# A change to a kernel

A Trainium2 kernel in Tile. Each change is traced through the code before it is run; then its result is given, and at the end why.

## The inputs

From the reference program:

~~~python
D_MODEL = 1024
BATCH = 1
SEQ = 512
DEPTH = 4
N_MIXERS = 4
N_A = (DEPTH + 3) // 4
N_B = (DEPTH + 2) // 4
N_C = (DEPTH + 1) // 4
N_D = DEPTH // 4
HEAD_DIM = 64
NORM_EPS = 1e-5
FFN_HIDDEN = ((8 * D_MODEL + 3 * 256 - 1) // (3 * 256)) * 256
RW_HEADS = D_MODEL // HEAD_DIM
RW_N = HEAD_DIM
RW_DECAY_LORA = 64
RW_AAA_LORA = 64
RW_GATE_LORA = 128
RW_GN_EPS = 64e-5
SW_Q_HEADS = 16
SW_KV_HEADS = 2
SW_GROUP = SW_Q_HEADS // SW_KV_HEADS
SW_WINDOW = 128
SW_BLOCK = 128
ROPE_THETA = 10000.0
SG_CHUNK = 128
SG_WIDTH = 2 * D_MODEL
SG_GROUPS = 16
SG_GROUP_DIM = SG_WIDTH // SG_GROUPS
GLA_HEADS = 4
GLA_DK = D_MODEL // 2
GLA_DV = D_MODEL
GLA_HK = GLA_DK // GLA_HEADS
GLA_HV = GLA_DV // GLA_HEADS
GLA_GATE_LORA = 16
GLA_TAU = 16.0
GLA_CHUNK = 64
kernel_name = 'hybrid_interleaved_rwkv7_swa_sgu_gla'
~~~

The reference program's inputs, by name, type and shape:

~~~text
x: float32 [1, 512, 1024]
positions: int32 [1, 512]
norm_mix: float32 [4, 1024]
norm_ffn: float32 [4, 1024]
ffn_w_in: float32 [4, 1024, 5632]
ffn_w_out: float32 [4, 2816, 1024]
norm_final: float32 [1024]
rw_mu: float32 [1, 6, 1024]
rw_w_rkv: float32 [1, 3, 1024, 1024]
rw_w0: float32 [1, 1024]
rw_w1: float32 [1, 1024, 64]
rw_w2: float32 [1, 64, 1024]
rw_a0: float32 [1, 1024]
rw_a1: float32 [1, 1024, 64]
rw_a2: float32 [1, 64, 1024]
rw_g1: float32 [1, 1024, 128]
rw_g2: float32 [1, 128, 1024]
rw_k_k: float32 [1, 1024]
rw_k_a: float32 [1, 1024]
rw_r_k: float32 [1, 16, 64]
rw_gn_g: float32 [1, 1024]
rw_gn_b: float32 [1, 1024]
rw_w_o: float32 [1, 1024, 1024]
sw_w_qkv: float32 [1, 1024, 1280]
sw_b_qkv: float32 [1, 1280]
sw_sinks: float32 [1, 16]
sw_w_o: float32 [1, 1024, 1024]
sw_b_o: float32 [1, 1024]
sg_w_in: float32 [1, 1024, 4096]
sg_b_in: float32 [1, 4096]
sg_ln_g: float32 [1, 2048]
sg_ln_b: float32 [1, 2048]
sg_w_s: float32 [1, 16, 128, 128]
sg_b_s: float32 [1, 16, 128]
sg_w_o: float32 [1, 2048, 1024]
sg_b_o: float32 [1, 1024]
gla_w_in: float32 [1, 1024, 3088]
gla_w_a2: float32 [1, 16, 512]
gla_b_a: float32 [1, 512]
gla_gn_g: float32 [1, 1024]
gla_w_o: float32 [1, 1024, 1024]
~~~

## The kernel

This version passes the check below. Parts that the changes do not touch are left out, as marked.

~~~python
import bisect
import math
import re
from contextlib import ExitStack
import concourse.bass as bass
import concourse.tile as tile
from concourse import mybir
F32 = mybir.dt.float32
F32R = mybir.dt.float32r
I32 = mybir.dt.int32
AF = mybir.ActivationFunctionType
ALU = mybir.AluOpType
AX = mybir.AxisListType
PSUM = bass.MemoryType.PSUM
P = 128
S = 512
D = 1024
KT = D // P
HID = 2816
HT = HID // P
NB = S // P
EPS = 1e-5
SLOTS = 45
PARTS = ((4, 5), (0, 1), (2, 3))
WIDTHS = (512, 512, 512, 512, 384, 384)
TABLES = {AF.Exp: "exp", AF.Ln: "ln", AF.Sigmoid: "sigmoid", AF.Tanh: "tanh", AF.Silu: "silu", AF.Gelu: "gelu", AF.Sin: "sin"}
ALSO = {"exp": ("tanh",), "sigmoid": ("tanh",), "silu": ("sin", "tanh"), "gelu": ("tanh",)}
ORDERS = "ffppcpqcpqqcopcopcoo", "ppcpqcpqqcopcopcoo", "ppcpcpcopcopcoo", "cccococ"
LOCAL = "qqqqqaqaqaqaoaoooaoaoaoo"
FIRST = "v0v00v0v001v00v0vv"
PAIRED = "00110101010101"
EARLY = (("pa", 1), ("iv", 4), ("ew", 4), ("qk", 4), ("pe", 3))
LATE = (("pr", 1), ("mt", 4), ("tok", 3), ("wu", 2), ("vu", 4), ("out", 5))
VECS = ("norm_mix", "rw_mu", "rw_w0", "rw_a0", "rw_k_k", "rw_k_a", "rw_r_k", "rw_gn_g", "rw_gn_b", "norm_ffn", "sw_b_qkv", "sg_b_u", "gla_b_a",
        "sg_ln_g", "sg_ln_b")
class View:
    def __init__(self, buf, dims, p0, lo, steps):
# ... lines 38 to 52 left out
    def __getitem__(self, key):
        keys = key if isinstance(key, tuple) else (key,)
        dims, p0, lo = [], self.p0, self.lo
        for i, (n, s) in enumerate(self.dims):
            k = keys[i] if i < len(keys) else slice(None)
# ... lines 58 to 65 left out
    def rearrange(self, pattern, **sizes):
        left, right = [[g.strip("()").split() for g in re.findall(r"\([^)]*\)|\S+", x)] for x in pattern.split("->")]
        at = {}
        for g, (n, s) in zip(left, self.dims):
            known = math.prod(sizes.get(w, 1) for w in g)
            for w in reversed(g):
                m = sizes[w] if w in sizes else n // known
                at[w] = (m, s)
                s *= m
        dims = []
        for g in right:
            n, s = at[g[-1]]
            for w in reversed(g[:-1]):
                assert at[w][0] == 1 or at[w][1] == n * s, pattern
                n *= at[w][0]
            dims.append((n, s))
        return self.derive(dims, lambda t: t.rearrange(pattern, **sizes))
    def unsqueeze(self, axis):
        return self.derive(self.dims[:axis] + [(1, 0)] + self.dims[axis:], lambda t: t.unsqueeze(axis))
    def to_broadcast(self, shape):
        return self.derive([(n, s if n == m else 0) for (m, s), n in zip(self.dims, shape)], lambda t: t.to_broadcast(shape))
# ... lines 87 to 101 left out
class Slots:
    SPARE = 1
    def __init__(self, n):
        self.n, self.free, self.bufs = n, [0.0] * n, []
    def profile(self, total):
        import numpy as np
        self.need = np.zeros(total + 1, np.int32)
        for b in self.bufs:
# ... lines 110 to 121 left out
class Pool:
    def __init__(self, prog, name, bufs, kw):
        self.prog, self.name, self.bufs, self.psum = prog, name, bufs, kw.get("space") == PSUM
        self.slots, self.bufs_made = {}, []
        self.tile_pool = None
        def enter():
            self.guard = prog.tc.tile_pool(name=name, bufs=bufs, **kw)
# ... lines 129 to 133 left out
    def tile(self, shape, dtype, name):
        b = Buf(self, shape, dtype, name)
        self.bufs_made.append(b)
        dims, s = [], 1
        for n in reversed(shape[1:]):
            dims.insert(0, (n, s))
# ... lines 140 to 146 stand in the diff
    def __getattr__(self, what):
        return lambda *a, **k: self.prog.record(self, what, a, k)
class Program:
    WINDOW, SLACK, SEM = 700, 200.0, 100.0
    FREE, GAP, TAIL, TURN, ISSUE = 4, 450.0, 150.0, 92.0, 14.0
    NEAR = 80
# ... lines 153 to 156 left out
        self.tensor, self.vector, self.scalar = Engine(self, "PE", nc.tensor), Engine(self, "DVE", nc.vector), Engine(self, "ACT", nc.scalar)
        self.gpsimd, self.sync = Engine(self, "POOL", nc.gpsimd), Engine(self, "SP", nc.sync)
        self.cold, self.warm, self.fills = 0.0, None, 0
        self.turned(P, P, 0.0)
        self.recent, self.armed = [], False
    def pool(self, name, bufs, **kw):
# ... lines 163 to 168 stand in the diff
        return op
    def boundary(self, call, users):
        op = self.add("", call, 0.0, 0.0)
        for u in users:
            op.deps[u] = True
        if self.last:
            op.deps[self.last] = True
        self.last = op
        return op
    def record(self, eng, what, args, kw):
# ... lines 179 to 185 left out
        op = self.add(eng.name, lambda: getattr(eng.target, what)(*map(real, args), **{k: real(a) for k, a in kw.items()}), *self.price(eng.name, what, args, kw))
        if eng.name == "PE":
            tile = lambda n: 32 if n <= 32 else 64 if n <= 64 else P
            op.form = tile(args[1].dims[0][0]), tile(args[1].free())
            op.turn = self.TURN + (0.0 if args[1].dtype == F32R else 0.78 * op.form[1] * (0.55 if what == "transpose" else 1.0))
            op.at = [r * 4 + c for r in range(args[1].p0 // 32, (args[1].p0 + op.form[0]) // 32) for c in range(args[0].p0 // 32, (args[0].p0 + op.form[1]) // 32)]
            n = args[2].free() * (1 if args[2].dtype == F32R else 4) if what == "matmul" else 2 * P
            op.columns = (148 if n == 256 and what == "matmul" else n) * args[1].dims[0][0] / P
        if what == "dma_start":
            op.columns = 4.0 * math.prod(views[0].shape) * (1.85 if "accum_op" in kw else 1.0)
        if what == "activation":
            f = args[2] if len(args) > 2 else kw["func"]
            op.table = TABLES.get(f)
        for v, w in [(v, False) for v in reads] + [(v, True) for v in writes]:
            b = v.buf
            op.deps[b.pool.open] = True
# ... lines 202 to 215 left out
        op.bufs = [b for b in {v.buf: 0 for v in reads + writes}]
        return op
    def price(self, eng, what, args, kw):
        views = [a for a in list(args) + list(kw.values()) if isinstance(a, View)]
        n = max(v.free() for v in views)
        columns = sum(v.free() == 1 and v is not views[0] and n > 1 for v in views)
# ... lines 222 to 244 left out
    def run(self):
        ops, n = self.ops, len(self.ops)
        for op in ops:
            op.wait = len(op.deps)
# ... lines 249 to 255 left out
        dma, table, work = 0.0, None, {}
# ... lines 257 to 260 left out
        while order < n:
# ... lines 262 to 264 left out
            for op in ops[limit:new]:
                if op.wait == 0:
# ... lines 267 to 269 left out
            for e, lst in avail.items():
                cand, floor = None, None
                for i, op in lst:
# ... lines 273 to 301 left out
                    if floor <= now[e] and (e != "PE" or cand[2].form == self.form):
# ... lines 303 to 306 left out
            if best is None:
                raise RuntimeError("no instruction can go on at %d of %d: %s" % (order, n, [(e, len(l)) for e, l in avail.items()]))
            s, i, op, r, e = best
            if e == "PE" and self.warm and op.ready > 0.0:
# ... lines 311 to 314 left out
            if op.table and op.table != table and not (table and op.table in ALSO.get(table, ())):
                table = op.table
            cost = op.cost
            if e == "PE":
                if op.form != self.form:
                    self.turned(*op.form, s)
                    cost += op.turn
                s = max(r, self.issue, *[self.quads[q] for q in op.at])
                self.issue = s + self.ISSUE
                tick = int(s // self.TICK)
                if work.get(tick - 1, 0.0) < self.BUSY:
                    self.cold += cost
# ... lines 327 to 332 stand in the diff
                for q in op.at:
                    self.quads[q] = end
            if op.lat == 2000.0:
                dma = max(dma, s + 1100.0) + max(450.0, op.columns / 333.0)
                fin = dma + 1500.0
            op.end = end
            for b in op.bufs:
                if not b.held:
                    b.pool.slots[b.name].take(b, head)
            op.call()
            op.done = True
            order += 1
            for b in op.bufs:
                b.till = max(b.till, fin if op.lat == 2000.0 else end + 60.0)
# ... lines 347 to 349 left out
            for o in op.outs:
                raw = o.deps[op]
                if o.eng == e and e == "PE":
                    t = s
                elif o.eng == "":
                    t = end
                elif o.eng == e:
                    t = (fin if raw else end) if op.lat != 2000.0 else fin
                else:
                    t = fin if raw else (end + self.SEM if op.lat != 2000.0 else fin)
                o.ready = max(o.ready, t)
                o.wait -= 1
                if o.wait == 0 and o.i < limit:
                    bisect.insort(avail[o.eng], (o.i, o))
        self.time = max(now.values())
    def turned(self, rows, cols, t):
        self.form, self.issue, self.quads = (rows, cols), t, [t] * 16
    def keep_warm(self, now, s, work):
        pool, call, first = self.warm
# ... lines 369 to 387 left out
    def ahead_of_cold(self, now, s, op, work):
        pool, call, first = self.warm
        free = pool.slots["ps"].free
        t, end = max(s, now["PE"]), s + op.cost
# ... lines 392 to 400 left out
        for _ in range(n):
            cost = 224.0 + (self.TURN if self.form != (P, P) else 0.0)
# ... lines 403 to 418 left out
    def count(self, work, span, t, cost, columns):
# ... lines 420 to 423 left out
        part = min(1.0, ((n + 1) * span - t) / cost)
# ... lines 425 to 434 left out
class K:
# ... lines 436 to 439 left out
        self.sm = self.pool("sm", 2)
# ... lines 441 to 456 left out
    def pool(self, name, bufs, es=None, **kw):
# ... lines 458 to 462 left out
    def weight_pools(self, raw, part, es=None, **kw):
# ... lines 464 to 472 left out
    def load_h(self):
# ... lines 474 to 497 left out
    def bank(self):
        return self.ps.tile([P, S], F32, name="ps")
# ... lines 500 to 514 left out
    def mm3(self, out, ah, al, bh, bl, start, stop):
        mm = self.nc.tensor.matmul
        mm(out, ah, bh, start=start, stop=False, skip_group_check=True)
        mm(out, ah, bl, start=False, stop=False, skip_group_check=True)
        mm(out, al, bh, start=False, stop=stop, skip_group_check=True)
# ... lines 520 to 536 left out
        runs = [ks[i:i + 2] for i in range(0, len(ks), 2)]
# ... lines 538 to 556 left out
    def finish(self, half, nh):
# ... lines 558 to 560 left out
        for b in bs:
            sq = self.slot()
# ... lines 563 to 589 left out
    LEFT = {(0, 0): 'x11', (1, 0): 'x12', (1, 1): 'x22', (0, 1): 'x21'}
# ... lines 591 to 612 left out
    def rsqrt(self, y, x):
        nc = self.nc
        n = x.shape[-1]
        t = self.sm.tile([P, 64], F32, name="rs_t")[:, :n]
        nc.vector.tensor_scalar(y.bitcast(I32), x.bitcast(I32), -0.5, float(0x5f3759df), op0=ALU.mult, op1=ALU.add)
        for _ in range(3):
            nc.vector.tensor_mul(t, y, y)
            nc.vector.scalar_tensor_tensor(t, x, -0.5, t, op0=ALU.mult, op1=ALU.mult)
            nc.vector.scalar_tensor_tensor(y, t, 1.5, y, op0=ALU.add, op1=ALU.mult)
    def rcol(self, b0=0, b1=NB):
        nc = self.nc
        ms, col = [self.sm.tile([P, NB], F32, name=n)[:, :b1 - b0] for n in ("ms", "rcol")]
# ... lines 625 to 629 left out
    def token_squares(self):
        nc = self.nc
        ss, ms = self.sm.tile([P, 2 * NB], F32, name="ss2"), self.sm.tile([P, NB], F32, name="ms")
        st, mv = self.lay.tile([P, 2, 6], F32, name="xst"), self.lay.tile([P, 2], F32, name="xmv")
# ... lines 634 to 649 left out
    def rstd(self, ms=None):
        nc = self.nc
        if ms is None:
            col = self.rcol()
        else:
            col = self.sm.tile([P, NB], F32, name="rcol")
# ... lines 656 to 659 left out
        bc = self.slot()
# ... lines 661 to 679 left out
    def ffn(self, i, g_next):
        nc, d = self.nc, self.d
        col = self.rcol()
# ... lines 683 to 687 left out
        for n, part in enumerate(PARTS):
# ... lines 689 to 701 left out
    def left_of(self, q, key):
        at = {v: k for k, v in self.LEFT.items()}
# ... lines 704 to 720 left out
    def seven(self, w, W, x, nsub=4):
# ... lines 722 to 730 left out
        def add(a, q):
            for (k, n), t in zip(us, a):
                nc.gpsimd.dma_start(t, w[q][:, k * W:(k + n) * W], accum_op=ALU.add)
        def mm(key, ps, raw, first, last):
            xs = x(key)
            for u, (k0, n) in enumerate(us):
                hi = self.wh.tile([P, 1024], F32R, name="whi")[:, :n * W]
                lo = self.wl.tile([P, 1024], F32R, name="wlo")[:, :n * W]
                if key in ('s7', 'x22') and n > 1:
                    for k in range(n):
                        c = slice(k * W, (k + 1) * W)
                        self.split(raw[u][:, c], hi[:, c], lo[:, c])
                else:
                    self.split(raw[u], hi, lo)
                for b in range(2):
                    for k in range(n):
                        c = slice(k * W, (k + 1) * W)
                        self.mm3(ps[b], *self.pick(xs, k0 + k, b), hi[:, c], lo[:, c], first and k0 + k == 0, last and k0 + k == nsub - 1)
# ... lines 749 to 775 left out
    def hidden(self, w, W, x, col, neg, gs, kh):
        nc = self.nc
        got, gate = {}, {}
        def copy(ps):
            e = [self.slot()[:, :W] for _ in range(2)]
            for b in range(2):
                nc.scalar.copy(e[b], ps[b])
            return e
# ... lines 784 to 848 left out
    def rwkv(self, g, g_next, slots):
# ... lines 850 to 853 left out
        one = lambda name, dt=F32, w=S: self.rw.tile([P, w], dt, name=name)
        vt = [[one(f"v{b}{c}") for c in range(2)] for b in range(NB)]
        twa, tg = one("twa"), one("tg")
        lp = self.pool("lp", 2, inner)
        keep, sel, rs = one("keep"), one("sel", w=46), one("kkrs", w=NB * 16)
# ... lines 859 to 885 left out
        rf, kf = [[t[:, j * S:(j + 1) * S] for t in [keepers.tile([P, 2 * S], F32, name="rk") for _ in range(KT // 2)] for j in range(2)] for _ in range(2)]
# ... lines 887 to 908 left out
        for n in range(KT):
            sq = tp.tile([P, S], F32, name="t")
            nc.scalar.activation(sq, kf[n], AF.Square, scale=v['rw_k_k'](n))
            o = n // 4 * 2
            nc.tensor.matmul(heads[n % 4 * 32:n % 4 * 32 + 32], sel[:, 14 - o:46 - o], sq, start=n < 4, stop=n >= 4)
        x = [mixed(0, k) for k in range(KT)]
        for n in range(KT):
            self.gemm(d['rw_w_r'][n], x, lambda ps: nc.scalar.copy(rf[n], ps))
            if n == 1:
                hs = tp.tile([P, S], F32, name="t")
                nc.scalar.copy(hs, heads)
# ... lines 920 to 922 left out
                hc = self.sm.tile([P, NB * 16], F32, name="kkss")
                nc.vector.tensor_scalar(hc.rearrange("p (b x) -> p b x", x=4), ps.rearrange("p (b x) -> p b x", x=32)[:, :, :4], 1e-24, None, op0=ALU.max)
                self.rsqrt(rs, hc)
            if n == 0:
                raw, ps = self.wr.tile([P, 1024], F32, name="wraw"), self.bank()
                nc.sync.dma_start(raw, d['rw_wa1'])
                for k in range(KT):
                    for j, c in enumerate((1, 4)):
                        r = slice(j * 64, j * 64 + 64)
                        nc.tensor.matmul(ps[r], raw[:, k * P + j * 64:k * P + j * 64 + 64], blend(c, k), start=k == 0, stop=k == KT - 1, skip_group_check=True)
                nc.scalar.activation(twa[:64], ps[:64], AF.Tanh)
                nc.scalar.activation(twa[64:], ps[64:], AF.Identity)
            if n == 4:
                lora(5, d['rw_g1'], P, tg, AF.Sigmoid)
        x = [mixed(3, k) for k in range(KT)]
        tall.close()
        cp = self.pool("cp", 1, early)
        mk = cp.tile([P, 7 * 64 + 1], F32, name="mk")
        nc.sync.dma_start(mk, d['rw_masks'])
        m = lambda j: mk[:, j * 64:(j + 1) * 64]
        self.mk = dict(prod=mk[:, :2 * P], low=(m(4), m(5)), b16=m(6), odd=mk[:, 7 * 64:])
# ... lines 944 to 952 stand in the diff
        self.pl = {n: self.pool(n, c, early) for n, c in EARLY}
        parts, late, subs = ExitStack(), ExitStack(), []
        self.pl["et"] = self.pl["mt"] = xp
        def ahead(n):
            cs = slice(n * 256, n * 256 + 256)
            wa, g2 = lp.tile([P, 256], F32, name="wa"), lp.tile([P, 256], F32, name="g2")
# ... lines 959 to 961 left out
            half = slice((n % 2) * 256, (n % 2) * 256 + 256)
            sb = dict(n=n, pairs=(2 * n, 2 * n + 1), cs=cs, wa=wa, g2=g2, v=[vt[b][n // 2][:, half] for b in range(NB)])
            subs.append(sb)
            yield from self.rwkv_prepare(sb, rf, kf, twa, keep, sel, rs, ka1)
            yield
        def solve(n):
            sb = subs[n]
            for hf in range(2):
                self.rwkv_products(sb, hf)
                yield
            yield from self.rwkv_inverse(sb)
            self.rwkv_direct(sb)
            yield
        def values():
            for c in range(2):
                yield from self.tok_runs(d['rw_w_v'], c * S, x, lambda b, ps: nc.scalar.copy(vt[b][c], ps))
        def both(n):
            yield from ahead(n)
            yield from solve(n)
        zero, dense, first = both(0), values(), [ahead(n) for n in range(1, 4)] + [iter(())] * 2
# ... lines 982 to 989 left out
        self.pl.update({m: self.pool(m, c, late, side="right") for m, c in LATE})
        oo = []
        for n in range(4):
            sb = subs[n]
            pair = [keepers.tile([P, 2 * S], F32R, name="rk") for _ in range(2)]
# ... lines 995 to 1001 stand in the diff
                for x in g:
                    pass
        self.load_h()
        self.rwkv_out_proj(oo, 0, 2)
        self.rwkv_out_proj(oo, 2, 4)
        self.rwkv_out_proj(oo, 4, 6)
# ... lines 1008 to 1021 left out
        for nh, (hi, lo) in enumerate(last):
            for b in range(NB):
                ps, t, c = self.bank(), slice(b * P, (b + 1) * P), slice(nh * S, nh * S + S)
                for k, (xh, xl) in enumerate(oo[6:]):
                    w = slice(k * S, (k + 1) * S)
# ... lines 1027 to 1031 left out
    def rwkv_out_proj(self, oo, k0, k1):
        nc = self.nc
        for nh in range(2):
            c, w = slice(nh * S, nh * S + S), []
# ... lines 1036 to 1049 left out
    def part(self, name, dt=F32, w=S):
        p = self.pl[name]
        return p.tile([P, w], dt, name="slot" if p is self.big else name)
    def rwkv_prepare(self, sb, rf, kf, twa, keep, sel, rs, ka1):
        nc, v = self.nc, self.v
        C, G = 64, 2
        NC = S // C
        DEC = math.exp(-0.5)
        col = lambda j: slice(j * P, (j + 1) * P)
        sb['pend'] = pend = self.pl["pe"].tile([P, G, NC], F32, name="pend")
        sb['bonus'] = bonus = self.pl["pe"].tile([P, NB, G, 2], F32, name="bonus")
        sb['qk'], sb['kb'], sb['kn'] = [], [], []
        rs3 = rs.rearrange("p (b j) -> p b j", b=NB)
        ew = []
        for i, p in enumerate(sb['pairs']):
            sw, a = self.part("ew"), self.part("ew")
            ew.append((sw, a))
            for t, q, nm in ((sw, slice(0, 64), 'rw_w0'), (a, slice(64, P), 'rw_a0')):
                ps = self.bank()
                nc.tensor.matmul(ps, sb['wa'][q, col(i)], twa[q], start=True, stop=True)
                nc.scalar.activation(t, ps, AF.Sigmoid, bias=v[nm](p))
        for i, p in enumerate(sb['pairs']):
            sw, a = ew[i]
            qk, kb = [self.hp.tile([P, 2 * S], F32, name="h") if sb['n'] == 1 else self.keepers.tile([P, 2 * S], F32, name="rk") if sb['n'] == 2
                      else self.part("qk", w=2 * S) for _ in range(2)]
            sb['qk'].append(qk)
            sb['kb'].append(kb)
            outer = lambda t: t.rearrange("p (b x c) -> p b x c", b=NB, x=4)[:, :, 0:4:3, :]
            inner = lambda t: t.rearrange("p (b x c) -> p b x c", b=NB, x=4)[:, :, 1:3, :]
            nat = lambda t: t.rearrange("p (b x c) -> p b x c", b=NB, x=2)
            e, ei, kk, wide = [self.part("et") for _ in range(4)]
            kn = sw
            nc.vector.tensor_tensor_scan(sw, keep, sw, 0.0, op0=ALU.mult, op1=ALU.add)
            nc.scalar.activation(e, sw, AF.Exp, scale=-DEC)
            nc.scalar.activation(ei, sw, AF.Exp, scale=DEC)
            nc.scalar.copy(wide.rearrange("p (b h d) -> p b h d", b=NB, h=2), rs3[:, :, p % 4 * 4 + p // 4 * 2:p % 4 * 4 + p // 4 * 2 + 2].unsqueeze(3).to_broadcast([P, NB, 2, 64]))
            nc.vector.tensor_copy(pend[:, i, :], self.blocks(e, NC)[:, :, C - 1])
            ps = self.bank()
            for b in range(NB):
                nc.tensor.transpose(ps[:, col(b)], wide[:, col(b)], self.ident)
            nc.vector.scalar_tensor_tensor(kk, kf[p], v['rw_k_k'](p), ps, op0=ALU.mult, op1=ALU.mult)
            nc.vector.tensor_mul(inner(qk)[:, :, :, 1:], nat(kk)[:, :, :, 1:], nat(e)[:, :, :, :C - 1])
            nc.vector.tensor_copy(inner(qk)[:, :, :, 0], nat(kk)[:, :, :, 0])
# ... lines 1093 to 1102 stand in the diff
        for i in range(G):
            for b in range(NB):
                nc.tensor.matmul(ps[b * 32:(b + 1) * 32, :P], sel[:, 14 - 2 * i:46 - 2 * i], sb['kn'][i][:, col(b)], start=i == 0, stop=i == G - 1)
        row = self.part("et")
        nc.scalar.copy(row[:, :P], ps[:, :P])
        ps = self.bank()
        nc.tensor.transpose(ps[:, :P], row[:, :P], self.ident)
        nc.vector.tensor_copy(bonus.rearrange("p b g h -> p b (g h)"), ps[:, :P].rearrange("p (b x) -> p b x", b=NB)[:, :, :4])
    def rwkv_products(self, sb, hf):
        nc, mk = self.nc, self.mk
        two = lambda t: t.rearrange("p (b c) -> p b c", b=2)
        if hf == 0:
            sb['pr'] = self.part("pr" if sb['n'] % 2 else "pa", w=8 * S)
        for i in range(2):
            ps = [self.bank(), self.bank()]
            for c in range(4):
                t = slice((hf * 4 + c) * P, (hf * 4 + c + 1) * P)
# ... lines 1120 to 1127 stand in the diff
    def rwkv_inverse(self, sb):
        nc, mk = self.nc, self.mk
        col = lambda j: slice(j * P, (j + 1) * P)
        zx = self.part("et")
        zx4 = zx.rearrange("p (t x u) -> p t x u", t=16, x=2)
        z = sb['pr']
        z3 = z.rearrange("p (u t) -> p t u", u=16)
        for k in range(4):
            r, o = slice(k * 32, k * 32 + 32), k % 2 * 32 + (P if k < 2 else 64)
            turn = lambda t: t.rearrange("p t u -> p u t")
            nc.scalar.copy(turn(zx4[r, :, 0, :]), turn(z3[r, o:o + 16, :]))
            nc.scalar.activation(turn(zx4[r, :, 1, :]), turn(z3[r, o + 16:o + 32, :]), AF.Identity, scale=mk['odd'][r])
# ... lines 1140 to 1154 stand in the diff
        halves = [(slice(0, 64), j) for j in range(8)], [(slice(64, P), j) for j in range(8)]
        blocks = [x for pair in zip(*halves) for x in pair]
        part = lambda t, r, j: t[r, j * 64:(j + 1) * 64]
        sb['inv'] = [None, None]
        yield
        def invert(k):
            zk = lambda r, j: z[r, k * 2048 + j * 256 + (64 if r.start else P):][:, :64]
            t0, u = self.part("mt"), self.part("mt")
            t5 = t0.rearrange("p (u k x j) -> p u k x j", u=8, k=2, x=2)
            for e in range(2):
                nc.vector.tensor_mul(t5[:, :, e], tu[:, k * 8:k * 8 + 8], b16[:, e].unsqueeze(1).to_broadcast([P, 8, 2, 16]))
            for lv in range(2):
                if lv == 0:
                    nc.vector.transpose(u, t0)
                else:
                    t0 = self.part("mt")
                    nc.vector.transpose(t0, u)
                yield
                ps = self.bank()
                for r, j in blocks:
                    nc.tensor.matmul(part(ps, r, j), zk(r, j), part(t0, r, j), start=True, stop=True)
                q = self.low[lv][k]
                for o in ((0, 32), (0,))[lv]:
                    c = slice(o, o + 16 * (lv + 1))
                    nc.scalar.activation(eight(q)[:, :, c], eight(ps)[:, :, c], AF.Identity, scale=mk['low'][lv][:, o:o + 1])
                yield
                ps = self.bank()
                for r, j in blocks:
                    nc.tensor.matmul(part(ps, r, j), part(q, r, j), part(u, r, j), start=True, stop=True)
                u2 = self.part("iv" if lv else "mt")
                nc.vector.tensor_add(u2, u, ps)
                u = u2
                yield
            sb['inv'][k] = u
        steps = [invert(k) for k in range(2)]
        for i, k in enumerate(PAIRED):
            next(steps[int(k)], None)
            if i % 7 == 6:
                yield
    def rwkv_direct(self, sb):
        nc = self.nc
        for i in range(2):
            ps = [self.bank() for _ in range(2)]
            for bb in range(2):
                kt, tp = self.part("mt"), self.bank()
                for j in range(4):
                    t = (bb * 4 + j) * P
                    nc.tensor.transpose(tp[:, j * P:(j + 1) * P], sb['qk'][i][:, t:t + P], self.ident)
                nc.scalar.copy(kt, tp)
                for b in range(2):
                    for h in range(2):
                        for c, ru in ((0, slice(64, P)), (1, slice(0, 64))):
                            o, j = (b * 2 + c) * P + h * 64, i * 4 + h * 2 + b
                            nc.tensor.matmul(ps[c][h * 64:(h + 1) * 64, (bb * 2 + b) * 64:(bb * 2 + b + 1) * 64], kt[ru, o:o + 64],
                                             sb['inv'][bb][ru, j * 64:(j + 1) * 64], start=True, stop=True)
            inner = sb['qk'][i].rearrange("p (b x c) -> p b x c", b=NB, x=4)
            for c in range(2):
                nc.scalar.copy(inner[:, :, 1 + c, :], ps[c][:, :NB * 64].rearrange("p (b c) -> p b c", b=NB))
    def rwkv_chain(self, sb, tg):
        nc, mk = self.nc, self.mk
        C, G, W = 64, 2, 256
        col = lambda j: slice(j * P, (j + 1) * P)
        hc = lambda i, h: slice(i * P + h * 64, i * P + (h + 1) * 64)
        mm = lambda *a, **k: nc.tensor.matmul(*a, skip_group_check=True, **k)
# ... lines 1219 to 1225 stand in the diff
            pc = lambda i, h, c, q: sb['pr'][:, (b // 2) * 2048 + unit(i, h) * 256 + c * P + q * 64:][:, :64]
            inv = lambda i, h: sb['inv'][b // 2][:, unit(i, h) * 64:(unit(i, h) + 1) * 64]
            ab, xb = self.bank(), self.bank()
            for i, h in heads:
                for c, (rv, ru) in enumerate(halves):
                    mm(ab[ru, hc(i, h)], pc(i, h, c, 1 - c)[rv], sb['v'][b][rv, hc(i, h)], start=i + h == 0, stop=True)
            w1 = self.part("wu", w=W)
            nc.scalar.copy(w1, ab[:, :W])
            for i, h in heads:
                for c, (rv, ru) in enumerate(halves):
                    mm(xb[:, c * W:(c + 1) * W][ru, hc(i, h)], inv(i, h)[ru], w1[ru, hc(i, h)], start=i + h == 0, stop=False)
            tok = self.part("tok")
            ps = self.bank()
            for c in range(2):
                for i in range(G):
                    nc.tensor.transpose(ps[:, col(c * 2 + i)], sb['kb'][i][:, col(b * 2 + c)], self.ident)
            nc.scalar.copy(tok, ps)
            if b % 2 == 0:
                y = self.part("out")
            vus = []
            for c, (rv, ru) in enumerate(halves):
                last = b == NB - 1 and c == 1
                x = xb[:, c * W:(c + 1) * W]
# ... lines 1249 to 1275 stand in the diff
                    mm(xb[rv, hc(i, h)], pc(i, h, c, c), vus[c][:, hc(i, h)], start=False, stop=True)
            nc.scalar.copy(y[:, (b % 2) * W:(b % 2 + 1) * W], xb[:, :W])
# ... lines 1278 to 1303 stand in the diff
                for j in range(2):
                    nc.tensor.transpose(t[:, (i * 2 + j) * P:(i * 2 + j + 1) * P], x[:, j * W + i * P:j * W + (i + 1) * P], self.ident)
        o = self.part("out")
        for i, p in enumerate(sb['pairs']):
            c = slice(i * W, (i + 1) * W)
            nc.tensor.matmul(gt[:, c], sb['g2'][:, i * P:(i + 1) * P], tg[:, hf * W:(hf + 1) * W], start=True, stop=True)
            nc.scalar.activation(o[:, c], yt[:, c], AF.Identity, scale=self.v['rw_gn_g'](p), bias=self.v['rw_gn_b'](p))
        nc.vector.tensor_add(o, o, bt)
        nc.vector.tensor_mul(o, o, gt)
        for i in range(2):
            self.split(o[:, i * W:(i + 1) * W], sb['oo'][i][0][:, hf * W:(hf + 1) * W], sb['oo'][i][1][:, hf * W:(hf + 1) * W])
    def row(self, ap, n=S):
# ... lines 1316 to 1320 left out
    def swa(self, g_next):
# ... lines 1322 to 1333 left out
        def project(n, dst):
            def ev(ps):
                nc.vector.tensor_mul(dst, ps, rbc)
                nc.scalar.activation(dst, dst, AF.Identity, bias=v['sw_b_qkv'](n))
# ... lines 1338 to 1367 left out
        def part(kv):
            for nh in range(2):
                c = slice(nh * S, nh * S + S)
                w = [self.weights(d['sw_w_o'].rearrange("(k p) n -> p k n", p=P)[:, k:k + 2, c], 2, S) for k in (kv * 4, kv * 4 + 2)]
                for b in range(NB):
                    ps, t = self.bank(), slice(b * P, (b + 1) * P)
                    for i in range(4):
                        hi, lo = w[i // 2]
                        self.mm3(ps, oo[kv * 4 + i][0][:, t], oo[kv * 4 + i][1][:, t], hi[:, i % 2, :], lo[:, i % 2, :], i == 0, i == 3)
                    nc.vector.tensor_add(self.h[b][:, c], ps, self.h[b][:, c])
                    if kv and b % 2:
                        self.finish(b // 2, nh)
                    yield
# ... lines 1381 to 1391 left out
    def attend(self, kv, b, q, kd, vt, sink, mask, oo):
# ... lines 1393 to 1398 left out
        mx, nm, sm, se = [self.sm.tile([P, 8], F32, name=n) for n in ("mx", "nm", "smx", "se")]
# ... lines 1400 to 1430 left out
        for kb in range(lo, 2):
# ... lines 1432 to 1444 left out
    def sgu(self, g_next):
# ... lines 1446 to 1451 left out
        for half, nh in ((0, 0), (0, 1), (1, 1)):
# ... lines 1453 to 1461 left out
        col, rbc = self.rstd()
        self.begin(g_next)
        st = self.lay.tile([P, NB, 4, 6], F32, name="st")
# ... lines 1465 to 1468 left out
        def done(t, c):
# ... lines 1470 to 1508 left out
        var = self.lay.tile([P, NB], F32, name="var")
        rs = self.lay.tile([P, NB], F32, name="lrs")
# ... lines 1511 to 1522 left out
        for hf in range(2):
# ... lines 1524 to 1596 left out
    def halves(self, y, gs, kh, half):
        W = y[0].shape[-1]
# ... lines 1599 to 1607 left out
    def gla(self, g_next):
        nc, d, v = self.nc, self.d, self.v
        H, DV, C = 4, 256, 64
        NC = S // C
# ... lines 1612 to 1617 left out
        col, rbc = self.rstd()
# ... lines 1619 to 1622 left out
        for half in range(2):
# ... lines 1624 to 1628 left out
        qk, q, at, kt, ebs = {}, [], [], [], []
# ... lines 1630 to 1674 left out
        for hd in range(H):
# ... lines 1676 to 1683 left out
        for b in range(NB):
            po = [self.bank(), self.bank()]
            ss, rs = self.sm.tile([P, H], F32, name="ss"), self.sm.tile([P, H], F32, name="grs")
# ... lines 1687 to 1715 left out
            for hd in range(H):
                o = po[hd // 2][:, half(hd)]
                sq = self.slot()
# ... lines 1719 to 1733 left out
        two = lambda: [self.slot() for _ in range(2)]
        for name, ps in self.seven(d['gla_w_p'][2], S, x):
            if name in ('m1', 'm5'):
                e = gt[(0, 0) if name == 'm1' else (1, 1)] = two()
                for b in range(2):
                    nc.scalar.copy(e[b], ps[b])
            elif name == 'm4':
                gt[1, 0] = two()
                gate(1, 0, ps, col)
            else:
# ... lines 1744 to 1749 left out
                if name != 'm3':
                    gate(*key, gt[key], neg if key[1] else col)
        self.out_fast(d['gla_w_o'], 4, lambda key: self.left_of(gs, key), True)
    def store(self):
        nc = self.nc
        for half in range(2):
            col = self.rcol(half * 2, half * 2 + 2)
            for j in range(2):
                b = half * 2 + j
                l, r = self.h[b][:, :S], self.h[b][:, S:]
                nc.vector.scalar_tensor_tensor(l, l, col[:, j:j + 1], self.g[0], op0=ALU.mult, op1=ALU.mult)
                nc.scalar.activation(r, r, AF.Identity, scale=col[:, j:j + 1])
                nc.sync.dma_start(self.d['out'][b * P:(b + 1) * P, :], self.h[b])
def consts():
    import numpy as np
    i = np.arange(P)
    freq = (10000.0 ** (-2.0 * (i % 32) / 64)).astype(np.float32).reshape(P, 1)
    s, t = i[:, None], i[None, :]
    s6, t6 = s % 64, t % 64
    even, odd = np.where(t < 64, s6 <= t6, s6 < t6), np.where(t < 64, s6 < t6, s6 <= t6)
    c = t[:, :64]
    low = [(s6 // (2 * m) == c // (2 * m)) & (s6 % (2 * m) >= m) & (c % (2 * m) < m) for m in (16, 32)]
# ... lines 1772 to 1778 stand in the diff
    out, r = {}, 0
    for k in VECS:
        m = n.get(k, 8)
        if r < P < r + m:
            r = P
        out[k] = r, m
        r += m
    return out
def arrays(inputs):
    import numpy as np
    a = {n: np.ascontiguousarray(inputs[n]) for n in _INS}
    a.update(consts())
    def groups(w, n=P):
        k, m = w.shape
        return np.ascontiguousarray(w.reshape(k // P, P, m // n, n).transpose(2, 1, 0, 3)).reshape(m // n, P, k // P * n)
    a['x_t'] = np.ascontiguousarray(a['x'][0].T)
    a['x'] = a['x'][0]
    a['norm_final'] = a['norm_final'].reshape(1, D)
    vecs = np.zeros((2 * P, P), np.float32)
    for n, (r, m) in vec_rows().items():
        src = inputs['sg_b_in'][:, :2048] if n == 'sg_b_u' else inputs[n]
        vecs[r:r + m] = np.asarray(src).reshape(m, P)
    a['vecs'] = vecs
    def quarters(w, rows, cols, W):
        n = rows[1] - rows[0]
        t = [w[r:r + n, c:c + W].reshape(n // P, P, W).transpose(1, 0, 2).reshape(P, -1) for c in cols for r in rows]
        return np.stack(t)
    w_in, w_out = a.pop('ffn_w_in'), a.pop('ffn_w_out')
    starts = [sum(WIDTHS[:j]) for j in range(7)]
    block = lambda w, j: quarters(w, (0, D // 2), (starts[j], HID + starts[j]), WIDTHS[j])
    a['ffn_w_a'] = np.stack([np.stack([block(w, j) for j in range(4)]) for w in w_in])
    a['ffn_w_b'] = np.stack([np.stack([block(w, j) for j in (4, 5)]) for w in w_in])
    part = lambda w, p: quarters(w, (starts[p[0]], starts[p[1]]), (0, S), S)
    a['ffn_o_a'] = np.stack([np.stack([part(w, p) for p in PARTS[1:]]) for w in w_out])
# ... lines 1813 to 1824 left out
    half = (0, D // 2)
# ... lines 1826 to 1848 left out
    for n, st in enumerate(stages):
# ... lines 1850 to 1884 left out
~~~

## The check

Each version is built for the chip and then run in the instruction-level simulator with its race detector on. The run must end, and the outputs must be finite and agree with the reference within bounds. A version can fail by a data race, a semaphore race, a deadlock, NaN or inf, wrong values, a read of memory that it has not written, or a refusal by the build. The simulator fills memory that was never written with NaN and refuses most reads of bytes that still belong to an earlier tile. Tile gives a tile its slot at its first write; tiles of one tag take their slots in the order in which the code first writes them, while other ready work may be reordered; a deadlock over slots is found when the kernel is built. The race detector takes semaphore waits and drains, with what follows from them, as order. Queue order serves between TensorE's matmuls and transposes, except in the row-tile case below; on another engine it does not order a compute instruction's write after an earlier compute instruction's read, whatever the distance. It also counts as data races, when nothing orders them, two engines on one PSUM bank and 32-partition quadrant, reads included; two matmuls from different row tiles of one tiling mode into one bank and quadrant; and two Pool instructions in which different Q7 cores both read or both write the same 16 partitions, the cores being counted from each operand's start partition. A wait on an engine's compute instruction covers its earlier compute instructions. Most reads of SBUF or PSUM bytes last written under another tensor's name are refused, padding included.

## Change 1, to the kernel above

~~~diff
--- before.py
+++ after.py
@@ -140,7 +140,19 @@
             s *= n
         return View(b, [(shape[0], 0)] + dims, 0, 0, ())
 class Op:
-    __slots__ = ("i", "eng", "call", "deps", "outs", "wait", "cost", "lat", "table", "bufs", "ready", "end", "done", "columns", "form", "at", "turn")
+    __slots__ = ("i", "eng", "call", "deps", "outs", "wait", "cost", "lat", "table", "bufs", "ready", "end", "done", "columns", "form", "at", "turn", "start", "crit", "tag")
+import sys as _sys
+def _tag():
+    f=_sys._getframe(2);
+    while f:
+        n=f.f_code.co_name
+        if n.startswith('rwkv_') and 'sb' in f.f_locals:
+            return n[5:]+str(f.f_locals['sb']['n'])
+        if n in ('rwkv_products_of','rwkv_out_proj','rwkv_park'): return 'proj%s'%f.f_locals['k0']
+        if n in ('ffn','swa','sgu','gla','store','load_h','values'): return n
+        if n=='rwkv': return 'rwkv:%d'%(f.f_lineno)
+        f=f.f_back
+    return ''
 class Engine:
     def __init__(self, prog, name, target):
         self.prog, self.name, self.target = prog, name, target
@@ -163,6 +175,7 @@
         return Pool(self, name, bufs, kw)
     def add(self, eng, call, cost, lat):
         op = Op()
+        op.tag = _tag()
         op.i, op.eng, op.call, op.cost, op.lat = len(self.ops), eng, call, cost, lat
         op.deps, op.outs, op.table, op.bufs, op.ready, op.end, op.done = {}, [], None, [], 0.0, 0.0, False
         self.ops.append(op)
@@ -327,6 +340,7 @@
                     cost *= 2
                 self.count(work, self.TICK, s, cost, op.columns)
             end = s + cost
+            op.start = s
             now[e] = max(now[e], end)
             fin = end + op.lat
             if e == "PE":
@@ -944,9 +958,7 @@
         ka1 = cp.tile([P, KT], F32, name="ka1")
         for p in range(KT):
             nc.vector.tensor_scalar(ka1[:, p:p + 1], v['rw_k_a'](p), -1.0, 1.0, op0=ALU.mult, op1=ALU.add)
-        self.st = [[cp.tile([P, 256], F32, name=f"st{c}{j}") for j in range(2)] for c in range(2)]
-        for t in self.st[0] + self.st[1]:
-            nc.gpsimd.memset(t, 0.0)
+        self.st = [[cp.tile([P, P], F32, name=f"st{c}{j}") for j in range(2)] for c in range(2)]
         self.low = [[cp.tile([P, S], F32, name=f"low{lv}{k}") for k in range(2)] for lv in range(2)]
         for t in self.low[0] + self.low[1]:
             nc.gpsimd.memset(t, 0.0)
@@ -995,7 +1007,7 @@
             sb['oo'] = [tuple(t[:, i * S:(i + 1) * S] for t in pair) for i in range(2)]
             oo += sb['oo']
             chain, other = self.rwkv_chain(sb, tg), solve(n + 1) if n < 3 else iter(())
-            out = (self.rwkv_out(sb, hf, sb['y'][hf], tg) for hf in range(2))
+            out = self.rwkv_norm(sb, tg, ((0, 1),) if n < 3 else ((0,), (1,)))
             for x in ORDERS[n]:
                 next({'c': chain, 'o': out, 'p': other, 'f': first[n], 'q': first[n + 1]}[x], None)
             for g in (first[n], chain, other, out):
@@ -1093,10 +1105,10 @@
             nc.scalar.activation(kn, a, AF.Identity, scale=v['rw_k_a'](p), bias=ka1[:, p:p + 1])
             nc.vector.tensor_mul(a, a, ei)
             nc.vector.scalar_tensor_tensor(inner(kb), nat(kk), -1.0, nat(a), op0=ALU.mult, op1=ALU.mult)
-            nc.vector.tensor_mul(kn, kn, kf[p])
+            nc.gpsimd.tensor_mul(kn, kn, kf[p])
             nc.vector.tensor_mul(outer(kb), nat(kn), nat(ei))
             nc.vector.scalar_tensor_tensor(kn, rf[p], v['rw_r_k'](p), kn, op0=ALU.mult, op1=ALU.mult)
-            nc.vector.tensor_mul(outer(qk), nat(rf[p]), nat(e))
+            nc.gpsimd.tensor_mul(outer(qk), nat(rf[p]), nat(e))
             sb['kn'].append(kn)
             yield
         ps = self.bank()
@@ -1120,8 +1132,6 @@
                 for h in range(2):
                     q = slice(h * 64, (h + 1) * 64)
                     nc.tensor.matmul(ps[h][:, c * P:(c + 1) * P], sb['kb'][i][q, t], sb['qk'][i][q, t], start=c == 0, stop=True, skip_group_check=True)
-            kb = sb['kb'][i][:, hf * S:(hf + 1) * S].rearrange("p (c x) -> p c x", c=4)
-            nc.vector.tensor_mul(kb, kb, sb['pend'][:, i, hf * 4:hf * 4 + 4].unsqueeze(2).to_broadcast([P, 4, P]))
             for h in range(2):
                 j = hf * 4 + i * 2 + h
                 nc.vector.tensor_mul(two(sb['pr'][:, j * S:(j + 1) * S]), two(ps[h]), mk['prod'].unsqueeze(1).to_broadcast([P, 2, 2 * P]))
@@ -1140,15 +1150,22 @@
         n, tt, tmp = self.part("et"), self.part("et"), self.part("et")
         nc.sync.dma_start(tt, self.d['rw_eye'])
         nc.vector.transpose(n, zx)
-        n2, t4 = n.rearrange("p (t b m) -> p t b m", t=16, b=2), tt.rearrange("p (j b i) -> p b j i", j=16, b=2)
-        n1 = zx[:, :256].rearrange("p (t m) -> p t m", t=16)
+        n2 = n.rearrange("p (t b m) -> p t b m", t=16, b=2)
+        n1, t1, x1 = [t.rearrange("p (t m) -> p t m", m=m) for t, m in ((zx[:, :256], 16), (tt[:, :256], 16), (tt[:, 272:336], 8))]
         nc.vector.tensor_add(n1, n2[:, :, 0, :], n2[:, :, 1, :])
-        for i in range(1, 16):
-            w = tmp[:, :i * i].rearrange("p (j m) -> p j m", j=i)
-            nc.vector.tensor_mul(w, n1[:, i, :i].unsqueeze(1).to_broadcast([P, i, i]), t4[:, 0, :i, :i])
-            nc.vector.tensor_reduce(t4[:, 0, :i, i], w, axis=AX.X, op=ALU.add)
-        nc.scalar.copy(t4[:, 1], t4[:, 0])
-        nc.vector.transpose(n, tt)
+        nq, tq = [t[:, :272].rearrange("p (q x) -> p q x", q=2)[:, :, :P].rearrange("p q (t m) -> p q t m", t=8) for t in (zx, tt)]
+        for i in range(1, 8):
+            w = n[:, :2 * i * i].rearrange("p (q j m) -> p q j m", q=2, j=i)
+            nc.vector.tensor_mul(w, nq[:, :, i, :i].unsqueeze(2).to_broadcast([P, 2, i, i]), tq[:, :, :i, :i])
+            nc.vector.tensor_reduce(tq[:, :, :i, i], w, axis=AX.X, op=ALU.add)
+        w = n.rearrange("p (j i m) -> p j i m", j=8, i=8)
+        eights = [P, 8, 8, 8]
+        nc.vector.tensor_mul(w, n1[:, 8:, :8].unsqueeze(1).to_broadcast(eights), t1[:, :8, :8].unsqueeze(2).to_broadcast(eights))
+        nc.vector.tensor_reduce(x1, w, axis=AX.X, op=ALU.add)
+        nc.vector.tensor_mul(w, t1[:, 8:, 8:].rearrange("p m i -> p i m").unsqueeze(1).to_broadcast(eights), x1.unsqueeze(2).to_broadcast(eights))
+        nc.vector.tensor_reduce(t1[:, :8, 8:], w, axis=AX.X, op=ALU.add)
+        nc.scalar.copy(tmp.rearrange("p (j b i) -> p j b i", j=16, b=2), t1.unsqueeze(2).to_broadcast([P, 16, 2, 16]))
+        nc.vector.transpose(n, tmp)
         tu = n.rearrange("p (j x u) -> p u x j", j=16, x=2)
         b16 = mk['b16'].rearrange("p (k x j) -> p k x j", k=2, x=2)
         eight = lambda t: t.rearrange("p (u c) -> p u c", u=8)
@@ -1219,7 +1236,7 @@
         lo, hi = slice(0, 64), slice(64, P)
         halves = (lo, hi), (hi, lo)
         heads = [(i, h) for i in range(G) for h in range(2)]
-        block = lambda t, h: t.rearrange("p (g x c) -> p g x c", g=G, x=2)[h * 64:(h + 1) * 64, :, h, :]
+        half = lambda i: slice(i * 64, (i + 1) * 64)
         st, sb['y'] = None, []
         for b in range(NB):
             unit = lambda i, h: i * 4 + h * 2 + b % 2
@@ -1249,27 +1266,29 @@
                 vu = self.part("vu", w=W)
                 vus.append(vu)
                 nc.scalar.copy(vu[rv], sb['v'][b][rv])
+                end = lambda i: sb['pend'][:, i, 2 * b + c:2 * b + c + 1]
                 if not last:
-                    pb = self.bank()[:, :W]
+                    pb = self.bank()[:, :P]
                     if st is not None:
-                        sp = self.part("wu", w=W)
+                        sp = self.part("wu", w=W)[:, :P]
                         for i in range(G):
-                            nc.scalar.activation(sp[:, col(i)], st[:, col(i)], AF.Identity, scale=sb['pend'][:, i, 2 * b + c:2 * b + c + 1])
+                            nc.scalar.activation(sp[:, half(i)], st[:, half(i)], AF.Identity, scale=end(i))
                 if st is not None:
                     for i in range(G):
                         q = sb['qk'][i][:, col(b * 2 + c)]
-                        mm(x[ru, col(i)], q[:, ru], st[:, col(i)], start=False, stop=False)
-                        mm(xb[rv, col(i)], q[:, rv], st[:, col(i)], start=c == 1 and i == 0, stop=False)
+                        for h, r in enumerate(halves[0]):
+                            mm(x[ru, hc(i, h)], q[r, ru], st[r, half(i)], start=False, stop=False)
+                            mm(xb[rv, hc(i, h)], q[r, rv], st[r, half(i)], start=c == 1 and i + h == 0, stop=False)
                 nc.scalar.copy(vu[ru], x[ru])
                 if not last:
                     for i, h in heads:
-                        mm(pb[halves[0][h], hc(i, h)], tok[:, hc(c * 2 + i, h)], vu[:, hc(i, h)], start=i == 0, stop=True)
+                        mm(pb[halves[0][h], half(i)], tok[:, hc(c * 2 + i, h)], vu[:, hc(i, h)], start=i == 0, stop=True)
                     ns = self.st[sb['n'] % 2][c]
-                    for h in range(2):
+                    for i in range(G):
                         if st is None:
-                            nc.vector.tensor_copy(block(ns, h), block(pb, h))
+                            nc.vector.tensor_scalar(ns[:, half(i)], pb[:, half(i)], end(i), None, op0=ALU.mult)
                         else:
-                            nc.vector.tensor_add(block(ns, h), block(pb, h), block(sp, h))
+                            nc.vector.scalar_tensor_tensor(ns[:, half(i)], pb[:, half(i)], end(i), sp[:, half(i)], op0=ALU.mult, op1=ALU.add)
                     st = ns
             for i, h in heads:
                 for c, (rv, ru) in enumerate(halves):
@@ -1278,26 +1297,37 @@
             if b % 2:
                 sb['y'].append(y)
             yield
-    def rwkv_out(self, sb, hf, y, tg):
+    def rwkv_norm(self, sb, tg, turns):
         nc = self.nc
-        H, W = 8, 256
+        H = 8
         hd = lambda t: t.rearrange("p (h c) -> p h c", h=H)
-        bc = lambda t, n=H: t.unsqueeze(2).to_broadcast([P, n, 64])
-        mean, var, rs = [self.sm.tile([P, H], F32, name=n) for n in ("gmean", "gvar", "grs8")]
-        sq, bv = self.part("out"), self.part("out")
+        bc = lambda t: t.unsqueeze(2).to_broadcast([P, H, 64])
+        for turn in turns:
+            var, rs = [self.sm.tile([P, 2 * H], F32, name=n)[:, :H * len(turn)] for n in ("gvar", "grs8")]
+            part = lambda t, j: t[:, j * H:(j + 1) * H]
+            for j, hf in enumerate(turn):
+                y, sq, mean = sb['y'][hf], self.part("out"), self.sm.tile([P, H], F32, name="gmean")
+                nc.vector.tensor_reduce(mean, hd(y), axis=AX.X, op=ALU.add)
+                nc.vector.tensor_scalar(mean, mean, 1.0 / 64, None, op0=ALU.mult)
+                nc.gpsimd.tensor_sub(hd(y), hd(y), bc(mean))
+                nc.scalar.activation(sq, y, AF.Square)
+                nc.vector.tensor_reduce(part(var, j), hd(sq), axis=AX.X, op=ALU.add)
+                if hf != turn[-1]:
+                    yield
+            nc.vector.tensor_scalar(var, var, 1.0 / 64, 64e-5, op0=ALU.mult, op1=ALU.add)
+            self.rsqrt(rs, var)
+            for j, hf in enumerate(turn):
+                nc.vector.tensor_mul(hd(sb['y'][hf]), hd(sb['y'][hf]), bc(part(rs, j)))
+                self.rwkv_out(sb, hf, tg)
+            yield
+    def rwkv_out(self, sb, hf, tg):
+        nc, y = self.nc, sb['y'][hf]
+        W = 256
+        bv = self.part("out")
         for j in range(2):
-            b = hf * 2 + j
-            bo = sb['bonus'][:, b].rearrange("p g h -> p (g h)")
             four = lambda t: t.rearrange("p (h c) -> p h c", h=4)
-            nc.gpsimd.tensor_mul(four(bv[:, j * W:(j + 1) * W]), four(sb['v'][b]), bc(bo, 4))
-        nc.vector.tensor_reduce(mean, hd(y), axis=AX.X, op=ALU.add)
-        nc.vector.tensor_scalar(mean, mean, 1.0 / 64, None, op0=ALU.mult)
-        nc.vector.tensor_sub(hd(y), hd(y), bc(mean))
-        nc.scalar.activation(sq, y, AF.Square)
-        nc.vector.tensor_reduce(var, hd(sq), axis=AX.X, op=ALU.add)
-        nc.vector.tensor_scalar(var, var, 1.0 / 64, 64e-5, op0=ALU.mult, op1=ALU.add)
-        self.rsqrt(rs, var)
-        nc.vector.tensor_mul(hd(y), hd(y), bc(rs))
+            bo = sb['bonus'][:, hf * 2 + j].rearrange("p g h -> p (g h)")
+            nc.gpsimd.tensor_mul(four(bv[:, j * W:(j + 1) * W]), four(sb['v'][hf * 2 + j]), bo.unsqueeze(2).to_broadcast([P, 4, 64]))
         yt, bt, gt = [self.bank() for _ in range(3)]
         for t, x in ((yt, y), (bt, bv)):
             for i in range(2):
@@ -1772,7 +1802,7 @@
     masks = [even, odd] + low + [s6 // 16 == c // 16, (s % 32 >= 16)]
     masks = np.concatenate([m.astype(np.float32) for m in masks], axis=1)
     f = np.arange(S)
-    eye = np.broadcast_to((f // 32 == f % 16).astype(np.float32), (P, S)).copy()
+    eye = np.broadcast_to((f // 16 == f % 16).astype(np.float32), (P, S)).copy()
     return {'rw_masks': masks, 'rw_eye': eye, 'rope_freq': freq}
 def vec_rows():
     n = dict(norm_mix=32, rw_mu=48, norm_ffn=32, sw_b_qkv=10, sg_b_u=16, gla_b_a=4, sg_ln_g=16, sg_ln_b=16)
~~~

### Trace

1. The diff, hunk by hunk.
- `Op.__slots__`, `_tag`, `op.tag`, `op.start`: scheduler bookkeeping; no instruction.
- `self.st` shrinks from [128,256] to [128,128]; its GpSimd memsets go.
- `out` becomes the generator `rwkv_norm`, turns `((0, 1),)` for n < 3, `((0,), (1,))` for n = 3.
- `rwkv_prepare`: two `tensor_mul` move from VectorE to GpSimd (`kn`, `outer(qk)`).
- `rwkv_products`: the scaling of `kb` by `pend` goes.
- `rwkv_inverse`: the 16×16 inversion becomes two 8×8 inversions plus a corner block; views on `zx`, `tt`, `n`, `tmp`.
- `rwkv_chain`: state as [128, 2×64]; state matmuls split per head into `x` and `xb`; `pb` 128 wide; `end(i)` applied at evacuation.
- `rwkv_norm`/`rwkv_out`: `gvar`, `grs8` grow to 16 columns; the mean subtraction moves to GpSimd.
- `consts`: `eye` becomes `f // 16 == f % 16`.

2. Bookkeeping. `_tag` walks frames to `rwkv_` functions holding `sb` and reads `sb['n']`, which `dict(n=n, ...)` sets. `start` and `tag` are in `__slots__`. No error arises here.

3. Removed memsets. Is `st` read unwritten? At b=0, c=0 `st is None`, so nothing reads it. `tensor_scalar(ns[:, half(i)], ...)` for i = 0, 1 writes columns 0:64 and 64:128 on all 128 partitions before `st = ns`. `pb` is filled by `mm(pb[halves[0][h], half(i)], ...)` for four (i, h): full coverage. Its flags: i=0 has `start` on partitions 0:64 and 64:128, separate quadrants; i=1 overwrites cleared columns 64:128. `sp[:, :P]` is written in both halves. Closed by these writes.

4. GpSimd moves. `kn`, `kf[p]`, `qk`, `rf[p]`, `e`, `y`, `mean` are all fp32 SBUF tiles starting at partition 0 with 128 partitions, so core k touches partitions 16k..16k+15 in every operand. No PSUM operand. `y` is written by `nc.scalar.copy(y[...], xb[:, :W])` before it is appended. Between the two moved multiplies, VectorE reads and rewrites `kn`; Tile supplies those cross-engine semaphores. Legal, and each core keeps to its own partitions.

5. Decay moved. Before, `kb` columns of chunk hf*4+c were scaled by `pend[:, i, hf*4+c]` after the product matmuls. `tok` is `kb` transposed, so `pb` partitions are key channels h*64+k, the same partitions as `pend`. Chunk index 2b+c equals `col(b * 2 + c)`. Scaling `pb` by `end(i)` equals scaling `kb`. `ns = pb*end + sp`, with `sp = st*end`. One PSUM tensor input only. Values are preserved.

6. Inversion views. `n1` = `zx[:, :256]` as (t,m) at 16t+m. `nq`: q stride 136, t stride 16. q=1 starts at 136 = 16·8+8, element (8,8): the second diagonal block. Highest index 136+127 = 263 < 272, inside `zx`, written in full by the earlier ScalarE copies; used indices stay below 256. `tt` holds the 16×16 identity in its first 256 columns; for f ≥ 256, f//16 ≥ 16, so zeros. At i=1, `w` is 2 wide; at i=7, 98 wide; `n` has already been consumed by `tensor_add`. `x1` = `tt[:, 272:336]`, disjoint from `t1`. With t[j,i] = T[i,j]: x1[j,i] = Σ N21[i,m]·T11[m,j]. The second product takes `t1[8+m, 8+i]` = T22[i,m] times x1[j,m], giving (T22·N21·T11)[i,j] into `t1[j, 8+i]`. That is T21 for T = I + N·T. `tmp` (j,b,i) repeats `t1` over b, the old layout. All patterns have at most three free dims. Correct.

7. Generator counts. n=0: ORDERS has o three times at the end; first `next` handles hf=0 and yields, the second handles hf=1 and both outputs, the third ends. In "ffppcpqcpqqcopcopcoo" there are five c and four o: c's at positions 4, 7, 11, 14, 17, o's at 12, 15, 18, 19. The first o follows three c, so b=1 has appended `y[0]`. The second o follows four c, so b=3 has appended `y[1]`. n=1 and n=2 show the same c/o pattern. n=3, "cccococ": o after three c, o after four c. No index error. Tag "out" has 5 slots: y0, y1, `sq`, then `bv` and `o`; `sq` is released after its reduce, so demand stays within 5. `rs_t` at 16 ≤ 64 columns.

8. State matmuls, operands. `q[r, ru]` has partitions r, `st[r, half(i)]` partitions r. For h=0 r = 0:64, for h=1 r = 64:128. The contraction is now 64, so the tile is 64×64, with the row position taken from the operands' start partition, as the Trainium skill, "TensorE: Matmul & The Clock Gate", states. Before, `q[:, ru]` spanned 128 rows: one row tile.

9. State matmuls, destinations, b=0, c=1 (first trip with `st`): rv = 64:128, ru = 0:64, `x = xb[:, 256:512]`.
- i=0,h=0: rows 0:64 → `x[0:64, 0:64]`, quadrants 0,1; rows 0:64 → `xb[64:128, 0:64]`, quadrants 2,3, `start=True`.
- i=0,h=1: rows 64:128 → `x[0:64, 64:128]`, quadrants 0,1; rows 64:128 → `xb[64:128, 64:128]`, quadrants 2,3.
- i=1 repeats this on columns 128:256.
`x` is a view of `xb`, one `self.bank()` tile. So two 64×64 matmuls from different row tiles write one bank and the same quadrants, two instructions apart.

10. Does anything order them? Their columns are disjoint, and both read `q` and `st`, ready before the first; no data dependency and no other engine's instruction lies between. Tile gives two TensorE instructions queue order only, which does not suffice across row tiles. The Trainium skill, "PSUM — Partial Sum Buffer", states that different row tiles cannot access one bank at once and that software must synchronise them; such writes raised the collision error when measured. `skip_group_check=True` adds no wait. Do the older 64×64 matmuls share this hazard? `mm(ab[ru, ...], pc(...)[rv], ...)` pairs rows lo with quadrants 2,3 and rows hi with 0,1, one row tile per quadrant. `rwkv_products` gives each h its own bank `ps[h]`; `rwkv_direct` gives each c its own bank. The new loop is the first to mix row tiles in one quadrant back to back. The dependency lines of `record` (202 to 215) are left out; the printed scheduler orders PE after PE by issue only (`t = s`). Reordering cannot help, since both row tiles must reach quadrants 0,1 with no wait between them. Data race.

11. Flags there. `start=c == 1 and i + h == 0` fires once, on quadrants 2,3, after `vu[ru]` of c=0 has read `xb[64:128, :256]`; later heads overwrite cleared columns. At b=0, c=0 no state term exists, and `xb[0:64, :256]` has bits cleared by the earlier start, so the final `start=False` overwrites. Values would be right absent the collision.

12. Weighing. Steps 2 to 7 and 11 close on coverage, operands, algebra and generator order; SBUF use shrinks in `cp` and grows by bytes in `sm`, so the build should accept the kernel. The one fault is in steps 9 and 10: matmuls from row tiles 0:64 and 64:128 into one bank and quadrant of `xb`, unordered, met on every schedule at b=0, c=1 of the first `rwkv_chain`. The forecast is a PSUM bank-conflict data race.

Verdict before the run: it fails with a data race (chance of passing: 8 in 100).

### Result

The version failed with a data race.

~~~text
PsumBankConflict: PSUM bank conflict (core 0): PE WRITE(ps_1979) and the earlier PE WRITE(ps_1979) both use PSUM bank 5, partitions 0-31, and nothing orders them: the earlier instruction is PE instruction #1013 and engine PE is only synchronized with PE instructions through #991. PSUM collision: two Tensor Engine matmuls from different row tiles (stationary operands at SBUF partitions 0 and 64, tiling mode 64x64) write the same PSUM bank quadrant (partitions 0-63 and 0-63) without ordering. The PE array runs different row tiles of one tiling mode concurrently; on trn2 this is NRT error 1004 (PSUM_COLLISION) at 4 or more fp32 columns per matmul and silently wrong sums at 1-2 columns.
Prior Instruction I-2090 :  PE Matmult out=[dt.float32@ps_1979_set+256:[[512, 64], [1, 64]]] in=[dt.float32@st00_2036_set:[[128, 64], [1, 64]], dt.float32@qk_1303_set+128:[[1024, 64], [1, 64]]] start_tensor_calc=False stop_tensor_calc=False tile_size=(64, 64) tile_position=(0, 0) 
Current Instruction I-2092 :  PE Matmult out=[dt.float32@ps_1979_set+320:[[512, 64], [1, 64]]] in=[dt.float32@st00_2036_set+8192:[[128, 64], [1, 64]], dt.float32@qk_1303_set+65664:[[1024, 64], [1, 64]]] start_tensor_calc=False stop_tensor_calc=False tile_size=(64, 64) tile_position=(64, 0) 
~~~

## Trying a fix

Steps 9 and 10 found this: I-2090 and I-2092 are the two `x[ru, hc(i, h)]` writes into `ps_1979` columns 256 and 320, row tiles 0 and 64, synchronized only through #991. The repair needs all 128 rows contracted, hence zeros outside each head's block.

~~~diff
--- before.py
+++ after.py
@@ -959,5 +959,7 @@
         for p in range(KT):
             nc.vector.tensor_scalar(ka1[:, p:p + 1], v['rw_k_a'](p), -1.0, 1.0, op0=ALU.mult, op1=ALU.add)
-        self.st = [[cp.tile([P, P], F32, name=f"st{c}{j}") for j in range(2)] for c in range(2)]
+        self.st = [[cp.tile([P, 256], F32, name=f"st{c}{j}") for j in range(2)] for c in range(2)]
+        for t in self.st[0] + self.st[1]:
+            nc.gpsimd.memset(t, 0.0)
         self.low = [[cp.tile([P, S], F32, name=f"low{lv}{k}") for k in range(2)] for lv in range(2)]
         for t in self.low[0] + self.low[1]:
@@ -1271,13 +1273,12 @@
                     pb = self.bank()[:, :P]
                     if st is not None:
-                        sp = self.part("wu", w=W)[:, :P]
+                        sp = self.part("wu", w=W)
                         for i in range(G):
-                            nc.scalar.activation(sp[:, half(i)], st[:, half(i)], AF.Identity, scale=end(i))
+                            nc.scalar.activation(sp[:, col(i)], st[:, col(i)], AF.Identity, scale=end(i))
                 if st is not None:
                     for i in range(G):
                         q = sb['qk'][i][:, col(b * 2 + c)]
-                        for h, r in enumerate(halves[0]):
-                            mm(x[ru, hc(i, h)], q[r, ru], st[r, half(i)], start=False, stop=False)
-                            mm(xb[rv, hc(i, h)], q[r, rv], st[r, half(i)], start=c == 1 and i + h == 0, stop=False)
+                        mm(x[ru, col(i)], q[:, ru], st[:, col(i)], start=False, stop=False)
+                        mm(xb[rv, col(i)], q[:, rv], st[:, col(i)], start=c == 1 and i == 0, stop=False)
                 nc.scalar.copy(vu[ru], x[ru])
                 if not last:
@@ -1285,9 +1286,10 @@
                         mm(pb[halves[0][h], half(i)], tok[:, hc(c * 2 + i, h)], vu[:, hc(i, h)], start=i == 0, stop=True)
                     ns = self.st[sb['n'] % 2][c]
-                    for i in range(G):
+                    for i, h in heads:
+                        r, t = halves[0][h], hc(i, h)
                         if st is None:
-                            nc.vector.tensor_scalar(ns[:, half(i)], pb[:, half(i)], end(i), None, op0=ALU.mult)
+                            nc.vector.tensor_scalar(ns[r, t], pb[r, half(i)], end(i)[r], None, op0=ALU.mult)
                         else:
-                            nc.vector.scalar_tensor_tensor(ns[:, half(i)], pb[:, half(i)], end(i), sp[:, half(i)], op0=ALU.mult, op1=ALU.add)
+                            nc.vector.scalar_tensor_tensor(ns[r, t], pb[r, half(i)], end(i)[r], sp[r, t], op0=ALU.mult, op1=ALU.add)
                     st = ns
             for i, h in heads:
~~~

Each state matmul again reads 128 rows, so no 64-row state tile meets another in `xb`; the zero blocks keep the heads apart. `pb` stays narrow and the decay stays at evacuation. The four state tiles take back 2048 bytes per partition, and `gvar` and `grs8` add 128 at two buffers. That space total is the main risk, beside faults hidden in the later inversion and normalisation code. Passing is likely. Chance of passing: 83 in 100.

The patched version passed the check.

The run confirms that the patched version passes, though not on a chip. The patch cures the fault: the 128-row state matmuls have one row position, and no wait is added. It gives up the narrow state, the dropped memsets and the two-instruction evacuation, now four; narrow `pb` and the moved decay stay. "needs all 128 rows contracted" is too strong: separate banks for the two row tiles could also serve.

## Why change 1 failed

The rule comes from the message and from the Trainium skill, "PSUM — Partial Sum Buffer": different row tiles of one tiling mode may not write one bank and quadrant unsynchronised, even at disjoint columns. At 64 columns a chip would return error 1004 too. Before the change, `q[:, ru]` and `st[:, col(i)]` spanned 128 partitions, one row tile, and the zeroed off-diagonal blocks of the state kept the heads apart.

The trace in hindsight. The forecast was right, by the right cause; steps 8 to 10 decided it and hold. Step 7 opens with a miscount: it says the order for n=0 has o three times at the end, but "ffppcpqcpqqcopcopcoo" has four o, at positions 12, 15, 18 and 19, as the step's own list gives; its conclusion is unaffected. Step 10 rested partly on the left-out dependency lines of `record`; the message settles that doubt. The patched version keeps the decay at evacuation and the new inversion, so its pass bears out the values of steps 5 and 6 within the check's bounds. The per-head matmuls of step 11 are gone from it, so their values were not run to a comparison.

To carry over. When a matmul over 128 partitions is split into smaller row tiles, list for each part its row tile, PSUM bank and quadrants. Two row tiles of one tiling mode that write one bank and quadrant with nothing but queue order between them can collide, even at disjoint columns.
